# A change to a kernel

A Trainium2 kernel in Tile. Each change is traced through the code before it is run; then its result is given, and at the end why.

## The inputs

From the reference program:

~~~python
D_MODEL = 1024
BATCH = 1
SEQ = 128
DEPTH = 2
DEC_BATCH = 1
DEC_SEQ = 256
PAST_LEN = 128
GRID_W = 64
D_CONV = D_MODEL // 2
CONV_WIDTH = 31
HEAD_DIM = 64
N_HEADS_NA = D_MODEL // 128
D_NA = N_HEADS_NA * HEAD_DIM
WIN_H_MAX = 8
WIN_W = 16
QB_W = 16
KB_W = 2 * WIN_W
ROPE_BASE = 10000.0
Q_BLOCK = 128
D_GM = D_MODEL // 2
GM_CHUNK = 128
GM_GROUPS = 4
GM_CH = D_GM // GM_GROUPS
N_BRANCH = 3
D_IN = 2 * D_CONV + 3 * D_NA + 2 * D_GM + N_BRANCH * D_MODEL
N_EGROUPS = 4
EXP_PER_GROUP = 8
N_EXPERTS = N_EGROUPS * EXP_PER_GROUP
TOP_K = 2
D_EXPERT = D_MODEL // 8
ALPHA = (2 * DEPTH) ** 0.25
BETA = (8 * DEPTH) ** -0.25
LN_EPS = 1e-5
NEG_INF = -1e30
kernel_name = "hybrid_diffusion_conv_natten_gmlp_hmoe_step"
~~~

The reference program's inputs, by name, type and shape:

~~~text
x_prompt: float32 [1, 128, 1024]
x_sample: float32 [1, 256, 1024]
cache_na_k: float32 [1, 2, 128, 8, 64]
cache_na_v: float32 [1, 2, 128, 8, 64]
c: float32 [1, 1024]
c_ctx: float32 [1024]
w_ada: float32 [2, 1024, 6144]
b_ada: float32 [2, 6144]
w_in: float32 [2, 1024, 6656]
conv_dw: float32 [2, 31, 512]
conv_b: float32 [2, 512]
conv_ln_g: float32 [2, 512]
conv_ln_b: float32 [2, 512]
conv_pw: float32 [2, 512, 1024]
na_rpb: float32 [2, 8, 15, 31]
na_out: float32 [2, 512, 1024]
gm_ln_g: float32 [2, 512]
gm_ln_b: float32 [2, 512]
gm_ws: float32 [2, 4, 128, 128]
gm_bs: float32 [2, 4, 128]
gm_out: float32 [2, 512, 1024]
w_o: float32 [2, 1024, 1024]
ln1_g: float32 [2, 1024]
ln1_b: float32 [2, 1024]
rg_w: float32 [2, 1024, 4]
rg_b: float32 [2, 4]
re_w: float32 [2, 4, 1024, 8]
re_b: float32 [2, 4, 8]
moe_w1: float32 [2, 32, 1024, 128]
moe_w3: float32 [2, 32, 1024, 128]
moe_w2: float32 [2, 32, 128, 1024]
ln2_g: float32 [2, 1024]
ln2_b: float32 [2, 1024]
~~~

## The kernel

This version passes the check below. Parts that the changes do not touch are left out, as marked.

~~~python
import math
from contextlib import ExitStack
import numpy as np
import concourse.bass as bass
import concourse.tile as tile
from concourse import mybir
F32 = mybir.dt.float32
F32R = mybir.dt.float32r
BF16 = mybir.dt.bfloat16
I32 = mybir.dt.int32
U32 = mybir.dt.uint32
AF = mybir.ActivationFunctionType
# ... lines 13 to 16 left out
L = 2
D = 1024
NP, NS, T = 128, 256, 384
NT = 3
# ... lines 21 to 23 left out
NQUAD = 8
NHALF = 16
# ... lines 26 to 33 left out
C_ID, C_ONE, C_COS, C_SIN, C_I256, C_TOK, C_I32, C_I4, C_Q, C_Z = 0, 128, 256, 512, 768, 1024, 1032, 1064, 1068, 1100
NCONST = 1101
Q_DW, Q_CB, Q_CG, Q_CBB, Q_RW, Q_RB = 0, 124, 128, 132, 136, 456
NPAR = 496
def make_consts():
# ... lines 39 to 54 left out
    c[:, C_I32:C_I32 + 32] = np.arange(32)[None]
# ... lines 56 to 63 left out
class Kern:
    def __init__(self, ctx, tc, a):
# ... lines 66 to 70 left out
        self.w2_ins = {}
        self.hT_ins = {}
        self.h_ins = {}
    def bank(self, tag, bufs=2):
        return self.psum.tile([128, 512], F32, tag=tag, name="ps_" + tag, bufs=bufs)
    def mm3(self, out, whi, wlo, xhi, xlo, first, last):
        mm = self.nc.tensor.matmul
        mm(out, whi, xhi, start=first, stop=False)
        mm(out, whi, xlo, start=False, stop=False)
        mm(out, wlo, xhi, start=False, stop=last)
    def act(self, out, in_, f, **k):
        return self.nc.scalar.activation(out, in_, f, **k)
    def split(self, hi, lo, x, scale=1.0, eng=None):
        self.act(hi, x, AF.Copy, scale=scale)
        if self.late is not None:
# ... lines 86 to 90 left out
    def rstd(self, out, var):
# ... lines 92 to 94 left out
        self.rstd_ins = nc.gpsimd.tensor_tensor(out, t, self.mhalf, op=ALU.pow).ins
    def step_side(self):
        for g in list(self.side):
            try:
                next(g)
            except StopIteration:
                self.side.remove(g)
    def setup(self):
# ... lines 103 to 106 left out
        self.rawp = P("rawp", bufs=6)
        self.hp = P("hp", bufs=3)
        self.wrp = P("wrp", bufs=3)
# ... lines 110 to 116 left out
        self.con = self.cp.tile([128, NCONST], F32, name="con")
        self.first_dma(self.con[:, 0:C_ONE], a["con"][:, 0:C_ONE])
# ... lines 119 to 123 left out
        c = self.con
# ... lines 125 to 136 left out
        self.m_d = [self.dp.tile([2, 2, 2048], F32, name=f"m_d{l}") for l in range(L)]
    def setup2(self):
        nc, a = self.nc, self.a
        self.first_dma(self.con[:, C_ONE:], a["con"][:, C_ONE:])
# ... lines 141 to 149 left out
    def ada0(self, q):
        nc = self.nc
        ps = self.bank("ms")
# ... lines 153 to 160 left out
    def ada0_end(self, q):
        nc, ps = self.nc, self.adaps
        sb = self.mix.tile([128, 128], F32, tag="tmp", name="adasb", bufs=3)
        self.act(sb, ps[:, 0:128], AF.Copy)
        p2 = self.bank("ms")
        nc.tensor.transpose(p2[:, 0:128], sb, self.ident)
        mT = self.mT[0]
        nc.vector.tensor_tensor(
            mT[:, 0:16, :].rearrange("p (h q r) s -> p q h r s", h=2, r=2)[:, q],
            p2[:, 0:128].rearrange("p (h r x) -> p h r x", h=2, r=2)[:, :, :, 0:2],
            self.bT[:, 0, 0:16].rearrange("p (h q r) -> p q h r", h=2, r=2)[:, q].unsqueeze(3).to_broadcast([128, 2, 2, 2]),
            op=ALU.add)
    def ada(self, l, g):
        nc, a = self.nc, self.a
        ps = self.bank("ms")
        for kp in range(4):
# ... lines 177 to 183 left out
            yield
        sb = self.mix.tile([128, 512], F32, tag="tmp", name="adasb", bufs=3)
        self.act(sb, ps, AF.Copy)
        yield
        p2 = self.bank("ms")
# ... lines 189 to 191 left out
        nc.vector.tensor_tensor(
# ... lines 193 to 195 left out
            .unsqueeze(3).to_broadcast([128, 4, 4, 2]),
# ... lines 197 to 200 left out
        if g > 0:
# ... lines 202 to 206 left out
            for t in range(4):
                nc.gpsimd.dma_start(self.m_d[l][g - 1, :, t * 512:(t + 1) * 512], sb[32 * t:32 * t + 2, :])
        yield
    def fold_ln(self, sc, sh, par, q, name):
        nc = self.nc
        g = par[:, 8 * q:8 * q + 8].unsqueeze(2).to_broadcast([128, 8, 2])
        b = par[:, 8 * q + 8:8 * q + 16].unsqueeze(2).to_broadcast([128, 8, 2])
        o = self.sm.tile([128, 2, 8, 2], F32, tag=name, name=name, bufs=1)
        nc.vector.tensor_tensor(o[:, 0], sc, g, op=ALU.mult)
        nc.vector.tensor_tensor(o[:, 1], sc, b, op=ALU.mult)
        nc.vector.tensor_tensor(o[:, 1], o[:, 1], sh, op=ALU.add)
        return o[:, 0], o[:, 1]
    def run(self, gen):
# ... lines 220 to 225 stand in the diff
            ada = [("a", l, g, kp) for g in (1, 2) for kp in range(4)]
            if l + 1 < L:
                ada += [("a", l + 1, 0, kp) for kp in range(4)]
            for n in range(NPIECE // 4):
# ... lines 230 to 234 left out
                if n >= 1 and ada:
                    o.append(ada.pop(0))
            o += [("e", l, j) for j in range(NHALF)]
        self.order = [(*k, h) for k in o for h in range(2)]
        self.pos = {k: i for i, k in enumerate(self.order)}
        self.loaded = {}
# ... lines 241 to 247 stand in the diff
            if self.chain is not None:
                es.enter_context(self.tc.issue_after(self.chain.ins))
            self.chain = self.nc.sync.dma_start(out, in_)
    def load_first(self):
        a = self.a
        while self.first_loads:
# ... lines 254 to 257 left out
            else:
                h = int(self.first_loads[0][2]) if kind == "a" else n % 4 // 2
                k = ("a", 0, 0, n, h) if kind == "a" else ("w", 0, n // 4, h)
                if k not in self.loaded:
                    if self.nload - self.ndone >= self.NRAW:
                        return
                    self.loaded[k] = self.rawp.tile([128, 2048], F32, tag="raw", name="w_raw")
                    self.nload += 1
                c = slice(0, 2048) if kind == "a" else slice(n % 2 * 1024, (n % 2 + 1) * 1024)
                src = a["wada"][n, h] if kind == "a" else a["wst"][n // 4, h]
                self.first_dma(self.loaded[k][:, c], src[:, c])
            self.first_loads.pop(0)
    def load_to(self, n):
        if self.first_loads:
            return
        while self.nload < min(n, self.limit):
            k = self.order[self.nload]
            if k[0] == "e" and k[2] % 5 >= 3:
                w = self.wx.tile([128, 2048], F32, tag="wx", name="w_x")
            else:
                w = self.rawp.tile([128, 2048], F32, tag="raw", name="w_raw")
# ... lines 279 to 289 stand in the diff
        if j < NHALF and ("2", l, j) not in self.loaded:
            if j % 4 == 3:
                w2 = self.rp.tile([128, 2048], F32, tag="w2", name="w2")
            else:
                w2 = self.wrp.tile([128, 2048], F32, tag="wr", name="w2")
            self.w2_ins[l, j] = self.nc.sync.dma_start(w2, self.a["w2"][l * NHALF + j])
            self.loaded["2", l, j] = w2
    def get(self, k):
        self.load_to(self.pos[k] + 1)
        return self.loaded[k]
# ... lines 300 to 306 stand in the diff
        raw = self.get(("w", l, n // 4, n % 4 // 2))[:, (n % 2) * 1024:(n % 2 + 1) * 1024]
        if l == 0 and 3 <= n < 6:
            w = [self.B.tile([128, 1024], F32R, tag="B", name="wr0") for _ in range(2)]
        elif n >= NPIECE - 2:
            w = self.wx.tile([128, 2, 1024], F32R, tag="wx", name="w_l")
            w = [w[:, 0, :], w[:, 1, :]]
        else:
            w = self.wrp.tile([128, 2, 1024], F32R, tag="wr", name="wr")
            w = [w[:, 0, :], w[:, 1, :]]
        if l > 0 and n < 3:
            with self.tc.issue_after((self.x2_ins, self.h_ins[3], self.h_ins[6])[n].ins):
# ... lines 318 to 321 left out
        if n % 2 == 1:
            if self.late is not None:
# ... lines 324 to 335 left out
    def make_hT(self, l, x, q=None):
# ... lines 337 to 346 left out
        for d in range(8) if q is None else (2 * q, 2 * q + 1):
            ps = self.bank("ms" if l == 0 else ("sc", "tp")[d % 2])
# ... lines 349 to 358 left out
    def start(self, x):
        nc, mT = self.nc, self.mT[0]
        acc = [self.bank(t) for t in ("mm", "mm", "sc", "sc", "tp", "tp")]
# ... lines 362 to 369 left out
        def high(q):
            for d in (2 * q, 2 * q + 1):
                ps = self.bank("ms")
# ... lines 373 to 378 left out
        def low(q):
            for d in (2 * q, 2 * q + 1):
                nc.vector.tensor_tensor(self.hlo[:, d, :], hs.pop(d), self.hhi[:, d, :].bitcast(F32), op=ALU.subtract)
        def warm(n):
            zero = self.mix.tile([128, 512], F32, tag="tmp", name="zero", bufs=3)
            nc.vector.memset(zero, 0.0)
            for _ in range(n):
# ... lines 386 to 390 left out
        def low_part(n):
            for f in late.pop(n):
# ... lines 393 to 395 left out
        with self.tc.manual_schedule(engines={e.engine for e in (nc.tensor, nc.scalar, nc.vector)}):
# ... lines 397 to 399 left out
    def mm_ws(self, w, nk, ndb, rhi, rlo):
        wv = [z.rearrange("p (k c) -> p k c", k=nk) for z in w]
        out = []
        for b in range(ndb):
            ps = self.bank("mm")
# ... lines 405 to 409 left out
    def mm_ts(self, w, kh, ps, xhi, xlo, tiles=range(NT)):
        wv = [z.rearrange("p (k c) -> p k c", k=4) for z in w]
        for i in tiles:
            o = ps[i][:, 0:256]
            for k in range(4):
                kk = kh * 4 + k
                st, en = kh == 0 and k == 0, kh == 1 and k == 3
                mm = self.nc.tensor.matmul
                s = slice(i * 128, (i + 1) * 128)
                mm(o, xhi[:, kk, s], wv[0][:, k, :], start=st, stop=False)
                mm(o, xhi[:, kk, s], wv[1][:, k, :], start=False, stop=False)
                mm(o, xlo[:, kk, s], wv[0][:, k, :], start=False, stop=en)
    def conv(self, l):
# ... lines 423 to 425 left out
        for d in range(4):
            acc = self.mix.tile([128, W], F32, tag="cacc", name="cacc", bufs=1)
            pad = self.pad[:, d, :]
            for j in range(KTAP):
# ... lines 430 to 434 left out
                if j % 4 == 3:
                    yield
# ... lines 437 to 439 left out
            yield
# ... lines 441 to 447 left out
        yield
        mu = self.bank("ms")
# ... lines 450 to 455 left out
        yield
        vr = self.bank("ms")
# ... lines 458 to 461 left out
        nc.gpsimd.tensor_tensor(sd, sd, self.mhalf.to_broadcast([128, NT]), op=ALU.pow)
        yield
# ... lines 464 to 466 left out
        rs = self.bank("ms")[:, :T]
        nc.tensor.matmul(rs, self.one512, dg, start=True, stop=True)
        yield
# ... lines 470 to 473 left out
        for d in range(4):
# ... lines 475 to 482 left out
            yield
        self.br_conv = (hi, lo)
    def gmlp(self, l):
# ... lines 486 to 488 left out
        nc.sync.dma_start(gw[:, 512:1024], a["bs"][l:l + 1, :].to_broadcast([128, 512]))
        gb = self.B.tile([128, 1024], F32, tag="B", name="gmgb")
        nc.sync.dma_start(gb, a["gmgb"][l:l + 1, :].to_broadcast([128, 1024]))
# ... lines 492 to 494 left out
        yield
# ... lines 496 to 502 left out
        yield
        for i in range(NT):
            nc.vector.tensor_scalar(v[:, i, :], v[:, i, :], mv[:, i, 0:1], rs[:, i:i + 1],
                                    op0=ALU.subtract, op1=ALU.mult)
            nc.gpsimd.tensor_tensor(v[:, i, :], v[:, i, :], gb[:, 0:512], op=ALU.mult)
            nc.vector.tensor_tensor(v[:, i, :], v[:, i, :], gb[:, 512:1024], op=ALU.add)
            yield
        hi = self.B.tile([128, 4, T], F32R, tag="B", name="gmhi")
        lo = self.B.tile([128, 4, T], F32R, tag="B", name="gmlo")
        for g in range(4):
            ps = self.bank("ms")
# ... lines 514 to 517 left out
            nc.vector.tensor_tensor(t.rearrange("p (n q) -> p n q", n=NT),
                                    ps[:, :T].rearrange("p (n q) -> p n q", n=NT),
                                    gw[:, 512 + g * 128:512 + (g + 1) * 128].unsqueeze(1).to_broadcast([128, NT, 128]),
# ... lines 521 to 525 left out
    def attn(self, l, j):
# ... lines 527 to 568 left out
        S = []
# ... lines 570 to 617 left out
    def mixer(self, l):
# ... lines 619 to 629 left out
        gates = {}
# ... lines 631 to 655 left out
        for n, it in enumerate(seq):
# ... lines 657 to 740 left out
            elif kind == "p":
# ... lines 742 to 749 left out
                pss = self.mm_ws(w, 4, 2, *self.cur)
# ... lines 751 to 788 left out
    def open_ln1(self, l):
# ... lines 790 to 793 left out
        self.wx = P("wx", bufs=4)
# ... lines 795 to 798 left out
        rows = self.rows = {}
        md = self.m_d[l]
        def load(name, src, pool):
            t = pool.tile([128, 1024], F32, tag=name if pool is self.lp else "row", name=name, bufs=1 if pool is self.lp else 2)
# ... lines 803 to 808 left out
        xs = [self.wx.tile([128, 2, D], F32, tag="wx", name="xs") for _ in range(2)]
        self.xs = [xs[0][:, 0], xs[0][:, 1], xs[1][:, 0]]
        src = a["x"] if l == 0 else self.x_d
        nc.sync.dma_start(xs[0], src[0:256, :].rearrange("(i p) c -> p i c", p=128))
        nc.sync.dma_start(xs[1][:, 0], src[256:T, :])
        g = load("lg", a["ln"][l * 4:l * 4 + 1, :], self.mo)
        b = load("lb", a["ln"][l * 4 + 1:l * 4 + 2, :], self.mo)
        for s in range(2):
            load(f"sc2{s}", md[1, s:s + 1, 0:1024], self.lp)
            load(f"sh2{s}", md[0, s:s + 1, 1024:2048], self.lp)
        for s in range(2):
            sc, sh = rows[f"sc2{s}"], rows[f"sh2{s}"]
# ... lines 821 to 825 left out
    def route_consts(self, l):
        nc, mo, par = self.nc, self.mo, self.par
        mT = self.mT[l]
        G, B = self.fold_ln(mT[:, 32:40, :], mT[:, 24:32, :], self.lnT[:, l, :], 0, "rf")
# ... lines 830 to 832 left out
        for s in range(2):
            tb = self.lp.tile([128, 8, 40], F32, tag="t", name="tb", bufs=2)
            nc.vector.tensor_tensor(self.rwG[:, s], rw, G[:, :, s:s + 1].to_broadcast([128, 8, 40]), op=ALU.mult)
            nc.vector.tensor_tensor(tb, rw, B[:, :, s:s + 1].to_broadcast([128, 8, 40]), op=ALU.mult)
            nc.vector.tensor_reduce(two[:, 0, s, :], self.rwG[:, s].rearrange("p k e -> p e k"), axis=AX.X, op=ALU.add)
            nc.vector.tensor_reduce(two[:, 1, s, :], tb.rearrange("p k e -> p e k"), axis=AX.X, op=ALU.add)
        ps = self.bank("ms")
        nc.tensor.matmul(ps[:, 0:160], self.one512, two.rearrange("p z s e -> p (z s e)"), start=True, stop=True)
        self.S = mo.tile([128, 2, NT, 40], F32, tag="SE", name="S")
        pv = ps[:, 0:160].rearrange("p (z s e) -> p z s e", z=2, s=2)
        for i in range(NT):
            nc.vector.tensor_scalar(self.S[:, :, i, :], pv[:, :, 1 if i == 0 else 0, :], 512.0, None, op0=ALU.mult)
        nc.vector.tensor_tensor(self.S[:, 1], self.S[:, 1], par[:, Q_RB:Q_RB + 40].unsqueeze(1).to_broadcast([128, NT, 40]),
                                op=ALU.add)
    def ln1_part(self, l, cc, ps, i, between=()):
        nc = self.nc
        cs = slice(cc * 256, (cc + 1) * 256)
        g1 = self.rows["g11" if i == 0 else "g10"]
# ... lines 851 to 858 left out
    def logit_tr(self, cc, i, ps):
        nc = self.nc
        if cc == 0 and i == 0:
            self.lg = self.bank("ms")
            self.rT = {}
            nc.tensor.matmul(self.lg[:, 0:120], self.one512, self.cT[:, 0:4, 2:32], start=True, stop=False, skip_group_check=True)
# ... lines 865 to 870 left out
    def logit_mm(self, cc, i):
        rT = self.rT.pop((cc, i))
        for k in range(2):
            self.nc.tensor.matmul(self.lg[:, i * 40:(i + 1) * 40], rT[:, k, :], self.rwG[:, 1 if i == 0 else 0, cc * 2 + k, :],
                                  start=False, stop=False, skip_group_check=True)
    def ln1_tile(self, l, i):
        nc, sm, mo = self.nc, self.sm, self.mo
        if i == 0:
            self.mv1 = sm.tile([128, NT, 2], F32, tag="mv1", name="mv1", bufs=1)
            self.rs1 = mo.tile([128, NT], F32, name="rs1")
            self.nm1 = mo.tile([128, NT], F32, name="nm1")
            self.nmean = mo.tile([128, NT], F32, name="nmean")
        nc.vector.bn_aggr(self.mv1[:, i, :], self.st1[:, i, :, :])
        self.rstd(self.rs1[:, i:i + 1], self.mv1[:, i, 1:2])
        nc.vector.tensor_scalar(self.nmean[:, i:i + 1], self.mv1[:, i, 0:1], -1.0, None, op0=ALU.mult)
    def last_col(self, l, w0, w1):
        nc, rows = self.nc, self.rows
        V, G = nc.vector, nc.gpsimd
# ... lines 889 to 891 left out
        def prod(i, h):
            if h == 0:
                ts[i] = self.bank(("sc", "tp", "mm")[i])
            self.mm_ts((w0, w1)[h], h, ts, self.mhi, self.mlo, (i,))
        def norm(i):
            self.act(t[i], self.r[:, i, :], AF.Identity, scale=self.rs1[:, i:i + 1], bias=self.nm1[:, i:i + 1])
        def nmul(i):
            G.tensor_tensor(self.nm1[:, i:i + 1], self.nmean[:, i:i + 1], self.rs1[:, i:i + 1], op=ALU.mult)
        def gain(eng, i, z=slice(0, D)):
            eng.tensor_tensor(t[i][:, z], t[i][:, z], rows["sc20"][:, z], op=ALU.mult)
        def bias(eng, i, z=slice(0, D)):
            eng.tensor_tensor(t[i][:, z], t[i][:, z], rows["sh20"][:, z], op=ALU.add)
# ... lines 904 to 907 left out
        with self.tc.manual_schedule(engines={e.engine for e in (V, G, nc.scalar, nc.tensor)}):
# ... lines 909 to 915 left out
            V.scalar_tensor_tensor(t[0], self.r[:, 0, :], self.nmean[:, 0:1], rows["sc21"], op0=ALU.add, op1=ALU.mult)
# ... lines 917 to 923 left out
            V.scalar_tensor_tensor(t[0], t[0], self.rs1[:, 0:1], rows["sh21"], op0=ALU.mult, op1=ALU.add)
# ... lines 925 to 931 left out
            self.logit = self.mo.tile([128, NT, 40], F32, name="logits")
# ... lines 933 to 951 left out
            t[2] = rows["g11"]
# ... lines 953 to 958 left out
            self.route(l, self.logit[:, :, 8:40])
            self.oh0 = self.onehot(0)
# ... lines 961 to 966 left out
    def warm(self, n):
        ps = self.bank("mm")
        for _ in range(n):
            self.nc.tensor.matmul(ps[:, 0:256], self.ident, self.con[:, 0:256], start=True, stop=True)
    def logits(self, i, step):
        V = self.nc.vector
        t = self.logit[:, i, :]
        if step == 0:
            V.scalar_tensor_tensor(t, self.S[:, 0, i, :], self.nmean[:, i:i + 1], self.lg[:, i * 40:(i + 1) * 40], op0=ALU.mult, op1=ALU.add)
        else:
            V.scalar_tensor_tensor(t, t, self.rs1[:, i:i + 1], self.S[:, 1, i, :], op0=ALU.mult, op1=ALU.add)
    def top(self, i):
        self.nc.vector.max(self.m8[:, i, :], self.logit[:, i, 0:8])
    def top_index(self, i):
        self.nc.vector.max_index(self.i8[:, i, :], self.m8[:, i, :], self.logit[:, i, 0:8])
    def route(self, l, el):
        nc, sm, mo = self.nc, self.sm, self.mo
        S = lambda name, shape, dt=F32: mo.tile([128, *shape], dt, name=name)
        N6 = 2 * NT
        m8, i8 = self.m8, self.i8
        lpt = lambda name, shape: self.lp.tile([128, *shape], F32, name=name)
        e8, j8 = S("e8", (NT, 8)), S("j8", (NT, 8), U32)
        gi = i8[:, :, 0]
        pen = lpt("pen", (NT, 4))
        nc.vector.tensor_tensor(pen, self.con[:, C_I4:C_I4 + 4].unsqueeze(1).to_broadcast([128, NT, 4]),
                                gi.unsqueeze(2).to_broadcast([128, NT, 4]), op=ALU.not_equal)
        em = lpt("em", (NT, 32))
        nc.vector.scalar_tensor_tensor(em.rearrange("p i (g e) -> p i g e", g=4),
                                       pen.unsqueeze(3).to_broadcast([128, NT, 4, 8]), NEG,
# ... lines 996 to 1002 left out
        nc.vector.tensor_tensor(E, self.con[:, C_I32:C_I32 + NE].unsqueeze(1).unsqueeze(1).to_broadcast([128, NT, 2, NE]),
                                ei.unsqueeze(3).to_broadcast([128, NT, 2, NE]), op=ALU.is_equal)
        Eb = S("Eb", (NT, NE), BF16)
        self.Eb_ins = nc.vector.tensor_tensor(Eb, E[:, :, 0, :], E[:, :, 1, :], op=ALU.add)
        pc = self.bank("ms")
# ... lines 1008 to 1015 left out
        nc.vector.tensor_tensor(pr, pc[:, 0:96].rearrange("p (i e) -> p i e", i=NT).unsqueeze(2).to_broadcast([128, NT, 2, NE]),
                                E, op=ALU.mult)
        self.rank = rank = S("rank", (NT, 2))
        nc.vector.tensor_reduce(rank.rearrange("p i c -> p (i c)"), pr.rearrange("p i c e -> p (i c) e"), axis=AX.X, op=ALU.add)
        self.sid = sid = S("sid", (NT, 2))
        ovf = S("ovf", (NT, 2))
        self.ovf_ins = nc.vector.tensor_scalar(ovf, rank, float(CAP), BIG, op0=ALU.is_ge, op1=ALU.mult)
        nc.vector.scalar_tensor_tensor(sid, ei, float(CAP), rank, op0=ALU.mult, op1=ALU.add)
        nc.vector.tensor_tensor(sid, sid, ovf, op=ALU.add)
        self.pc, self.m8, self.e8 = pc, m8, e8
# ... lines 1026 to 1036 stand in the diff
        with self.tc.issue_after(self.evac_ins.ins):
            self.act(ex, ex, AF.Exp)
        self.act(S("dum", (1,)), ex[:, 0, 0:1], AF.Silu)
        se = S("se", (NT, 2))
        nc.vector.tensor_reduce(se[:, :, 0], ex[:, :, 0:4], axis=AX.X, op=ALU.add)
        nc.vector.tensor_reduce(se[:, :, 1], ex[:, :, 4:6], axis=AX.X, op=ALU.add)
        nc.vector.reciprocal(se, se)
        nc.vector.tensor_tensor(se[:, :, 0], se[:, :, 0], se[:, :, 1], op=ALU.mult)
        self.W = S("W", (NT, 2))
        nc.vector.tensor_tensor(self.W, ex[:, :, 4:6], se[:, :, 0:1].to_broadcast([128, NT, 2]), op=ALU.mult)
    def second(self):
# ... lines 1048 to 1053 stand in the diff
        nb = S("nb", (NQUAD, 4))
        nc.gpsimd.memset(nb, 0.0)
        V.tensor_copy(nb[:, :, 1:4], full[:, :, 0:3])
        V.tensor_tensor(nb[:, :, 2:4], nb[:, :, 2:4], full[:, :, 0:2], op=ALU.add)
        V.tensor_tensor(nb[:, :, 3:4], nb[:, :, 3:4], full[:, :, 0:1], op=ALU.add)
        tb = S("tbl", (2, NE))
        t0 = tb[:, 0].rearrange("p (q e) -> p q e", e=4)
        V.tensor_scalar(t0, nb, 2.0, BIG, op0=ALU.is_ge, op1=ALU.mult)
        V.scalar_tensor_tensor(t0, nb, float(CAP), t0, op0=ALU.mult, op1=ALU.add)
        V.scalar_tensor_tensor(tb[:, 1], tb[:, 0], float(-CAP), self.con[:, C_Q:C_Q + NE], op0=ALU.add, op1=ALU.add)
        V.tensor_scalar(tb[:, 0], tb[:, 0], float(-CAP), None, op0=ALU.add)
        E6 = self.E.rearrange("p i c e -> p (i c) e")
        pr = self.ep.tile([128, 2, N6, NE], F32, tag="ys2", name="pr2", bufs=1)
        V.tensor_tensor(pr, E6.unsqueeze(1).to_broadcast([128, 2, N6, NE]), tb.unsqueeze(2).to_broadcast([128, 2, N6, NE]), op=ALU.mult)
        self.sB = sB = S("sB", (2, N6))
        V.tensor_reduce(sB.rearrange("p z n -> p (z n)"), pr.rearrange("p z n e -> p (z n) e"), axis=AX.X, op=ALU.add)
        rank = self.rank.rearrange("p i c -> p (i c)")
        m = S("m", (2, N6))
        V.tensor_scalar(m[:, 0], rank, float(CAP), BIG, op0=ALU.is_lt, op1=ALU.mult)
        V.tensor_scalar(m[:, 1], rank, float(2 * CAP), BIG, op0=ALU.is_ge, op1=ALU.mult)
        V.tensor_tensor(m[:, 0], m[:, 0], rank, op=ALU.add)
        V.tensor_tensor(m[:, 0], m[:, 0], m[:, 1], op=ALU.add)
        V.tensor_tensor(sB, sB, m[:, 0:1].to_broadcast([128, 2, N6]), op=ALU.add)
        for J in range(2):
            V.tensor_scalar(self.sidj[:, 4 + J, :], sB[:, 1], -256.0 * J, None, op0=ALU.add)
        w = S("wh", (2, NQUAD, 4))
        for i in range(2):
            V.scalar_tensor_tensor(w[:, i], nb, float(i), full, op0=ALU.is_equal, op1=ALU.mult)
        V.tensor_tensor(w, w, self.con[:, C_I4:C_I4 + 4].unsqueeze(1).unsqueeze(1).to_broadcast([128, 2, NQUAD, 4]), op=ALU.mult)
        wi = S("wi", (NQUAD, 2))
        V.tensor_reduce(wi.rearrange("p q i -> p i q"), w, axis=AX.X, op=ALU.add)
        self.who = S("who", (NQUAD, 2), I32)
        V.tensor_copy(self.who, wi)
        V.tensor_scalar(w[:, 0], nb, 2.0, float(CAP), op0=ALU.is_ge, op1=ALU.mult)
        V.tensor_tensor(w[:, 0], w[:, 0], cnt, op=ALU.add)
        self.most = S("most", (1,), I32)
        V.tensor_reduce(self.most, w[:, 0].rearrange("p q e -> p (q e)"), axis=AX.X, op=ALU.max)
    def slots(self):
        nc, mo, ep = self.nc, self.mo, self.ep
        N6 = 2 * NT
        RO = ep.tile([128, 2, N6, 128], F32R, tag="xT", name="RO", bufs=2)
        V = ep.tile([128, N6, 3 * NE], F32R, tag="ys", name="V", bufs=2)
        rank = self.rank.rearrange("p i c -> p (i c)")
        i64 = self.con[:, C_I256:C_I256 + 64]
        nc.vector.tensor_tensor(RO[:, 0].rearrange("p n (t r) -> p n t r", t=4),
                                i64[:, 0:32].unsqueeze(1).unsqueeze(1).to_broadcast([128, N6, 4, 32]),
                                rank.unsqueeze(2).unsqueeze(3).to_broadcast([128, N6, 4, 32]), op=ALU.is_equal)
        for z in range(2):
            nc.vector.tensor_tensor(RO[:, 1].rearrange("p n (i z r) -> p n i z r", i=2, z=2)[:, :, :, z, :],
                                    i64.rearrange("p (i r) -> p i r", i=2).unsqueeze(1).to_broadcast([128, N6, 2, 32]),
                                    self.sB[:, 0].unsqueeze(2).unsqueeze(3).to_broadcast([128, N6, 2, 32]), op=ALU.is_equal)
        E6 = self.E.rearrange("p i c e -> p (i c) e")
        nc.vector.tensor_tensor(V[:, :, 0:NE], E6,
                                self.con[:, C_TOK:C_TOK + N6].unsqueeze(2).to_broadcast([128, N6, NE]), op=ALU.mult)
        EW = ep.tile([128, N6, NE], F32, tag="ys", name="EW", bufs=2)
        nc.vector.tensor_tensor(EW, E6, self.W.rearrange("p i c -> p (i c)").unsqueeze(2).to_broadcast([128, N6, NE]),
# ... lines 1110 to 1112 left out
        ps = self.bank("ms")
        for z in range(2):
            for n in range(N6):
                nc.tensor.matmul(ps[:, z * 96:z * 96 + 96], RO[:, z, n, :], V[:, n, :], start=n == 0, stop=n == N6 - 1)
        sl = mo.tile([128, 6 * NE], F32, name="sl")
        nc.vector.tensor_copy(sl, ps[:, 0:6 * NE])
        val = mo.tile([128, 2, NQUAD], F32, name="val")
        gate = self.gate = mo.tile([128, 2, NQUAD], F32, name="gate")
# ... lines 1121 to 1125 left out
        red = mo.tile([128, 3, NQUAD], F32, name="red")
# ... lines 1127 to 1129 left out
        zc = self.con[:, C_Z:C_Z + 1]
        self.tokf = tokf = mo.tile([128, 2, 3], F32, name="tokf")
        ends = val[:, :, NQUAD - 1]
# ... lines 1133 to 1138 left out
        c2 = mo.tile([128, 2, NQUAD], F32, name="c2")
        z = mo.tile([128, 2, NQUAD], F32, name="z")
# ... lines 1141 to 1143 left out
        self.dst = mo.tile([128, 2, NQUAD], I32, name="dst")
        nc.vector.tensor_tensor(val, val, z, op=ALU.add)
        nc.vector.tensor_copy(self.dst[:, 0, :], val[:, 0, :])
        nc.vector.scalar_tensor_tensor(self.dst[:, 1, :], val[:, 1, :], 2.0, zc.to_broadcast([128, NQUAD]), op0=ALU.mult, op1=ALU.add)
    def onehot(self, J):
        nc = self.nc
        iota = self.con[:, C_I256:C_I256 + 256]
        oh = self.ohp.tile([128, NT, 256], F32R, tag="oh", name="oh", bufs=1)
        sj = self.sidj[:, J, :] if J else self.sid.rearrange("p i c -> p (i c)")
# ... lines 1153 to 1155 left out
                                                         op0=ALU.is_equal, op1=ALU.add)
        if J == 0:
            self.oh0_ins = self.oh_ins
        return oh
# ... lines 1160 to 1165 stand in the diff
        def evac(xT, z, ps):
            o = xT[:, z * 2:z * 2 + 2, :].rearrange("p d t -> p (d t)")
            if z % 2 == 0:
                self.evac_ins = self.act(o, ps, AF.Copy)
            else:
                nc.vector.tensor_copy(o, ps)
        def slot_rows(J):
            tag, bufs = ("xT", 2) if J < 4 else ("xB", 1)
            return ep.tile([128, 8, 256], F32, tag=tag, name=tag, bufs=bufs)
# ... lines 1175 to 1180 stand in the diff
                    d = z * 2 + d2
                    n = 0
                    for i in range(NT):
                        for t in (self.thi, self.tlo):
                            nc.tensor.matmul(ps[:, d2 * 256:(d2 + 1) * 256], t[:, i, d * 128:(d + 1) * 128], oh[:, i, :],
# ... lines 1186 to 1192 stand in the diff
            def mm(i, t, ds, first, last):
                for d in ds:
                    nc.tensor.matmul(ps[d // 2][:, d % 2 * 256:(d % 2 + 1) * 256], t[:, i, d * 128:(d + 1) * 128], oh[:, i, :],
                                     start=first and d % 2 == 0, stop=last and d % 2 == 1, skip_group_check=True)
            for n, (i, t) in enumerate(((0, self.thi), (1, self.thi), (0, self.tlo), (1, self.tlo))):
                mm(i, t, range(8), n == 0, False)
            mm(2, self.thi, range(8), False, False)
            mm(2, self.tlo, range(8), False, True)
            for z in range(4):
                evac(xT, z, ps[z])
            return xT
        def weights(q, kq):
            return self.get(("e", l, 2 * q + kq // 2, kq % 2)).rearrange("p (e k c) -> p e k c", e=4, k=2)
        def copies(w, who, n):
            hv = ep.tile([128, 2, 512], F32, tag="hv", name="hv", bufs=2)
            for i in range(2):
                src = w[:, bass.ds(who[i], 1)].rearrange("p o k c -> p (o k c)")
                if (n + i) % 3 == 2:
                    self.act(hv[:, i, :], src, AF.Copy)
                else:
                    nc.vector.tensor_copy(hv[:, i, :], src)
            return hv
        def up_first(ps, q, kq, xT):
            w = weights(q, kq)
            for kk in range(2):
                k = 2 * kq + kk
                for e in range(4):
                    c = q % 2 * 128 + e * 32
                    nc.tensor.matmul(ps[e * 32:(e + 1) * 32, 0:256], xT[:, k, c:c + 32], w[:, e, kk, :],
                                     start=k == 0, stop=k == 7, skip_group_check=True)
        def up_second(ps, q, kq, xB, who):
            hv = copies(weights(q, kq), who, kq).rearrange("p i (k c) -> p i k c", k=2)
            for kk in range(2):
                k = 2 * kq + kk
                for t in range(4):
                    i, h = t // 2, t % 2
                    c = q % 4 * 64 + i * 32
                    nc.tensor.matmul(ps[t * 32:(t + 1) * 32, 256:384], xB[:, k, c:c + 32], hv[:, i, kk, h * 128:(h + 1) * 128],
                                     start=False, stop=k == 7, skip_group_check=True)
            self.done()
        def hidden(ps):
            pv = ps[:, 0:384].rearrange("p (h m f) -> p h m f", h=3, m=2)
# ... lines 1235 to 1240 stand in the diff
                nc.tensor.matmul(pt[h * 64:(h + 1) * 64, 128:192].rearrange("p (i r) -> p i r", i=2), hid[:, 2, :], ident4[:, :, h, :],
                                 start=True, stop=True)
            hT = ep.tile([128, 192], F32, tag="hidT", name="hidT", bufs=2)
            nc.vector.tensor_copy(hT, pt[:, 0:192])
            return hT
        def down_mm(q, hT, who, tag="sc"):
            hv = []
            for z in range(2):
                w2 = self.loaded["2", l, 2 * q + z].rearrange("p (e c) -> p e c", e=4)
                po = self.bank(tag)
                for e in range(4):
                    nc.tensor.matmul(po[e * 32:(e + 1) * 32, :], hT[:, e * 32:(e + 1) * 32], w2[:, e, :], start=True, stop=True)
                hv.append(copies(w2.unsqueeze(2), who, z))
                yield po, z
            po = self.bank(tag)
            for z in range(2):
                for t in range(4):
                    i, h = t // 2, t % 2
                    nc.tensor.matmul(po[t * 32:(t + 1) * 32, z * 256:(z + 1) * 256], hT[:, 128 + i * 32:160 + i * 32],
                                     hv[z][:, i, h * 256:(h + 1) * 256], start=True, stop=True)
            yield po, 2
        def scatter(view, rows, dst, n):
            ins = nc.gpsimd.indirect_dma_start(
                out=view, out_offset=bass.IndirectOffsetOnAxis(ap=dst, axis=0),
                in_=rows, in_offset=None, bounds_check=n - 1, oob_is_err=False)
# ... lines 1266 to 1271 stand in the diff
            for po, z in down_mm(q, hT, who):
                if z == 0:
                    self.act(yv[:, :, 0, :], po.rearrange("p (h c) -> p h c", h=2), AF.Copy, scale=self.gate[:, 0, q:q + 1])
                elif z == 1:
                    nc.vector.tensor_scalar(yv[:, :, 1, :], po.rearrange("p (h c) -> p h c", h=2), self.gate[:, 0, q:q + 1], None, op0=ALU.mult)
                    scatter(self.y_d, ys, self.dst[:, 0, q:q + 1], 2 * T)
                else:
                    y2 = ep.tile([128, 512], F32, tag="ys2", name="ys2", bufs=1)
                    self.act(y2, po, AF.Copy, scale=self.gate[:, 1, q:q + 1])
                    scatter(self.y_d.rearrange("t (h c) -> (t h) c", h=2), y2, self.dst[:, 1, q:q + 1], 4 * T)
            for z in range(2):
                self.load_w2(l, 2 * q + z + 4)
        def down_keep(q, hT, who):
            ys = ep.tile([128, 2, D], F32R, tag="xT", name="ysk", bufs=2)
            y2 = ep.tile([128, 2, 512], F32R, tag="ys", name="ysk2", bufs=2)
            yv = ys.rearrange("p n (h z c) -> p n h z c", h=2, z=2)
            for po, z in down_mm(q, hT, who):
                g = self.gate[:, z // 2, q:q + 1]
                if z < 2:
                    hi, lo, src = yv[:, 0, :, z, :], yv[:, 1, :, z, :], po.rearrange("p (h c) -> p h c", h=2)
                else:
                    hi, lo, src = y2[:, 0, :], y2[:, 1, :], po
                self.act(hi, src, AF.Copy, scale=g)
# ... lines 1295 to 1331 stand in the diff
        o12 = self.ohp.tile([128, 2, T], F32R, tag="oh", name="oT", bufs=1)
        oT = [o0, o12[:, 0, :], o12[:, 1, :]]
        for k in range(3):
            nc.vector.tensor_scalar(oT[k][:, 0:256], iota, self.tokf[:, 0, k:k + 1], None, op0=ALU.is_equal)
            nc.vector.tensor_scalar(oT[k][:, 256:T], iota[:, 0:128], self.tokf[:, 1, k:k + 1], None, op0=ALU.is_equal)
        ys, y2 = down_keep(q, hT, who[q])
        ps = [[self.bank(("tp", "mm", "sc")[i]) for z in range(2)] for i in range(NT)]
        with tc.manual_schedule(engines={nc.tensor.engine}):
            for i in range(NT):
                for z in range(2):
                    c = slice(i * 128, (i + 1) * 128)
                    for n in range(2):
                        nc.tensor.matmul(ps[i][z], oT[0][:, c], ys[:, n, z * 512:(z + 1) * 512], start=n == 0, stop=False)
                    for n in range(2):
# ... lines 1346 to 1362 stand in the diff
        with tc.If(most > 2 * CAP):
            wo = self.wrp.tile([128, 2048], F32, tag="wr", name="wo")
            part = lambda c, n: wo[:, c:c + NT * n].rearrange("p (i e) -> p i e", i=NT)
            ix, gw = part(512, NE).bitcast(I32), part(640, NE)
            ixc, gwc, ov = part(768, 4).bitcast(I32), part(780, 4), wo[:, 792:794]
            for i in range(NT):
# ... lines 1369 to 1371 left out
                tok = self.con[:, C_TOK + 2 * i:C_TOK + 2 * i + 1]
# ... lines 1373 to 1382 left out
            t01 = ep.tile([128, 2, D], F32, tag="xT", name="t01", bufs=2)
            t2 = ep.tile([128, 2, D], F32, tag="xT", name="t2", bufs=2)
            tT = [t01[:, 0, :], t01[:, 1, :], t2[:, 0, :]]
            for i in range(NT):
                t = t2[:, 1, :]
                nc.vector.tensor_tensor(t, self.thi[:, i, :].bitcast(F32), self.tlo[:, i, :].bitcast(F32), op=ALU.add)
                for d in range(8):
                    ps = self.bank("tp")
                    nc.tensor.transpose(ps[:, 0:128], t[:, d * 128:(d + 1) * 128], self.ident)
                    nc.vector.tensor_copy(tT[i][:, d * 128:(d + 1) * 128], ps[:, 0:128])
            with tc.For_i(0, NQUAD, 1) as it:
                nc.vector.tensor_copy(ixc, ix[:, :, bass.ds(it * 4, 4)])
                nc.vector.tensor_copy(gwc, gw[:, :, bass.ds(it * 4, 4)])
                w = [self.wx.tile([128, 2048], F32, tag="wx", name="w_ov") for _ in range(4)]
                for h in range(4):
                    nc.sync.dma_start(w[h], a["w13"][bass.ds(it * 2 + (l * NHALF + h // 2), 1), h % 2].rearrange("o p c -> p (o c)"))
                w2 = [self.rawp.tile([128, 2048], F32, tag="raw", name="w2_ov") for _ in range(2)]
                for z in range(2):
                    nc.sync.dma_start(w2[z], a["w2"][bass.ds(it * 2 + (l * NHALF + z), 1)].rearrange("o p c -> p (o c)"))
                for e in range(4):
                    for i in range(NT):
                        ps = self.bank("mm")
# ... lines 1405 to 1409 left out
                        hid = ep.tile([128, 2, 64], F32, tag="hid", name="hidov", bufs=1)
                        self.act(hid, pv[:, :, 0, :], AF.Silu)
                        nc.vector.tensor_tensor(hid, hid, pv[:, :, 1, :], op=ALU.mult)
                        pt = self.bank("ms")
                        nc.tensor.transpose(pt[:, 0:128], hid.rearrange("p h f -> p (h f)"), self.ident)
                        hT = wo[:, 256:384]
                        nc.vector.tensor_copy(hT, pt[:, 0:128])
                        yo = wo[:, 1024:1024 + D]
                        yv = yo.rearrange("p (h z c) -> p h z c", h=2, z=2)
                        for z in range(2):
                            po = self.bank("sc")
                            nc.tensor.matmul(po, hT, w2[z][:, e * 512:(e + 1) * 512], start=True, stop=True)
# ... lines 1422 to 1429 left out
            t = self.rawp.tile([128, 2, D], F32, tag="raw", name="yy")
            nc.sync.dma_start(t, self.y_d.rearrange("(c t) d -> t c d", c=2)[i * 128:(i + 1) * 128])
            self.yy.append(t)
    def ln2(self, l, ps):
        nc, a, sm = self.nc, self.a, self.sm
        V, G = nc.vector, nc.gpsimd
        x2 = self.hp.tile([128, NT, D], F32, tag="H", name="x2")
        last = l == L - 1
        yy, rows = self.yy, self.rows
        Z = [slice(0, 512), slice(512, 1024)]
        st = [sm.tile([128, 6], F32, tag="st2", name="st2", bufs=3) for _ in range(NT)]
# ... lines 1441 to 1447 left out
        def mul(i, z):
            V.tensor_tensor(r[i][:, Z[z]], ps[i][z], rows["g20"][:, Z[z]], op=ALU.mult)
# ... lines 1450 to 1462 left out
        def end1(i):
            V.scalar_tensor_tensor(r[i], r[i], nm[i], rows["l2g"], op0=ALU.add, op1=ALU.mult)
        def end2(i):
            for z in Z:
                V.scalar_tensor_tensor(r[i][:, z], r[i][:, z], rs[i], rows["l2b"][:, z], op0=ALU.mult, op1=ALU.add)
                out(i, z)
        with self.tc.manual_schedule(engines={e.engine for e in (V, G, nc.scalar, nc.tensor)}):
            pair(G, 0, 1)
            with self.tc.issue_after(self.lo_ins.ins):
# ... lines 1472 to 1474 left out
            V.tensor_tensor(r[0], r[0], rows["g21"], op=ALU.mult)
# ... lines 1476 to 1479 left out
            with self.tc.issue_after(self.comb_ins.ins):
# ... lines 1481 to 1496 left out
            if last:
                G.tensor_tensor(r[0], r[0], rows["l2g"], op=ALU.mult)
# ... lines 1499 to 1502 left out
                for z in (1, 0):
                    G.tensor_tensor(r[0][:, Z[z]], r[0][:, Z[z]], rows["l2b"][:, Z[z]], op=ALU.add)
# ... lines 1505 to 1511 left out
        self.load_to(self.ndone + self.NRAW)
        return x2
    def spill(self, l, x):
        nc, a = self.nc, self.a
        rows = []
        for k in (2, 3):
            t = self.B.tile([128, D], F32, tag="B", name=f"l2{k}")
            nc.sync.dma_start(t, a["ln"][l * 4 + k:l * 4 + k + 1, :].to_broadcast([128, D]))
            rows.append(t)
        with self.tc.issue_after(self.lo_ins.ins):
            for i in range(NT):
                nc.gpsimd.tensor_tensor(x[:, i, :], x[:, i, :], rows[0], op=ALU.mult)
                nc.gpsimd.tensor_tensor(x[:, i, :], x[:, i, :], rows[1], op=ALU.add)
                nc.gpsimd.dma_start(self.x_d[i * 128:(i + 1) * 128, :], x[:, i, :])
    def moe(self, l):
# ... lines 1527 to 1532 left out
        self.ep = st.enter_context(tc.tile_pool(name=f"ep{l}", bufs=1, reuse_waits="tile"))
        ps = self.experts(l)
        if l == L - 1:
            t = self.rawp.tile([128, 2, D], F32, tag="raw", name="l2")
            for k, name in enumerate(("l2g", "l2b")):
                self.rows[name] = t[:, k, :]
                nc.sync.dma_start(t[:, k, :], a["ln"][l * 4 + 2 + k:l * 4 + 3 + k, :].to_broadcast([128, D]))
        else:
            self.limit = self.pos["w", l + 1, 0, 1] + 1
            self.load_to(self.limit)
# ... lines 1543 to 1564 left out
def layout(inp):
# ... lines 1566 to 1571 left out
    o["con"], o["tri"] = make_consts()
# ... lines 1573 to 1690 left out
~~~

## The check

Each version is built for the chip and then run in the instruction-level simulator with its race detector on. The run must end, and the outputs must be finite and agree with the reference within bounds. A version can fail by a data race, a semaphore race, a deadlock, NaN or inf, wrong values, a read of memory that it has not written, or a refusal by the build. The simulator fills memory that was never written with NaN and refuses most reads of bytes that still belong to an earlier tile. Tile gives a tile its slot at its first write; tiles of one tag take their slots in the order in which the code first writes them, while other ready work may be reordered; a deadlock over slots is found when the kernel is built.

## Change 1, to the kernel above

~~~diff
--- before.py
+++ after.py
@@ -220,6 +220,7 @@
         for _ in gen:
             pass
     NRAW = 6
+    ahead = NRAW
     def start_stream(self):
         o = []
         for l in range(L):
@@ -241,7 +242,6 @@
         self.nload = 0
         self.ndone = 0
         self.limit = self.pos["w", 1, 0, 0]
-        self.last_load = None
         self.prepped = {}
     def first_dma(self, out, in_):
         with ExitStack() as es:
@@ -279,11 +279,7 @@
             src = {"a": lambda: self.a["wada"][(k[1] * 3 + k[2]) * 4 + k[3], k[4]],
                    "w": lambda: self.a["wst"][k[1] * (NPIECE // 4) + k[2], k[3]],
                    "e": lambda: self.a["w13"][k[1] * NHALF + k[2], k[3]]}[k[0]]()
-            if k[0] == "e" and k[2] >= NHALF - 2:
-                with self.tc.issue_after(self.w2_ins[k[1], NHALF - 3].ins):
-                    self.nc.sync.dma_start(w, src)
-            else:
-                self.last_load = self.nc.sync.dma_start(w, src)
+            self.nc.sync.dma_start(w, src)
             self.loaded[k] = w
             self.nload += 1
     def load_w2(self, l, j):
@@ -300,7 +296,7 @@
     def done(self):
         self.ndone += 1
         self.load_first()
-        self.load_to(self.ndone + self.NRAW)
+        self.load_to(self.ndone + self.ahead)
     def prep(self, l, n):
         if n >= NPIECE or (l, n) in self.prepped:
             return
@@ -1026,11 +1022,6 @@
     def gates(self, lg):
         nc, mo, pc, m8, e8 = self.nc, self.mo, self.pc, self.m8, self.e8
         S = lambda name, shape, dt=F32: mo.tile([128, *shape], dt, name=name)
-        sid, N6 = self.sid, 2 * NT
-        self.sidj = S("sidj", (8, N6))
-        self.sidj_ins = nc.vector.scalar_tensor_tensor(self.sidj, self.con[:, C_I32:C_I32 + 8].unsqueeze(2).to_broadcast([128, 8, N6]),
-                                       -256.0, sid.rearrange("p i c -> p (i c)").unsqueeze(1).to_broadcast([128, 8, N6]),
-                                       op0=ALU.mult, op1=ALU.add)
         ex = S("ex", (NT, 6))
         nc.vector.tensor_tensor(ex[:, :, 0:4], lg[:, :, 0:4], m8[:, :, 0:1].to_broadcast([128, NT, 4]), op=ALU.subtract)
         nc.vector.tensor_tensor(ex[:, :, 4:6], e8[:, :, 0:2], e8[:, :, 0:1].to_broadcast([128, NT, 2]), op=ALU.subtract)
@@ -1048,6 +1039,9 @@
         nc, mo, V = self.nc, self.mo, self.nc.vector
         S = lambda name, shape, dt=F32: mo.tile([128, *shape], dt, name=name)
         N6 = 2 * NT
+        self.sidj = S("sidj", (6, N6))
+        V.scalar_tensor_tensor(self.sidj[:, 0:4], self.con[:, C_I32:C_I32 + 4].unsqueeze(2).to_broadcast([128, 4, N6]), -256.0,
+                               self.sid.rearrange("p i c -> p (i c)").unsqueeze(1).to_broadcast([128, 4, N6]), op0=ALU.mult, op1=ALU.add)
         cnt = self.pc[:, 96:128].rearrange("p (q e) -> p q e", e=4)
         full = S("full", (NQUAD, 4))
         V.tensor_scalar(full, cnt, float(CAP), None, op0=ALU.is_gt)
@@ -1160,6 +1154,7 @@
     def experts(self, l):
         nc, mo, ep, tc = self.nc, self.mo, self.ep, self.tc
         scat = []
+        aff = self.affine(l, scat)
         iota = self.con[:, C_I256:C_I256 + 256]
         ident4 = self.ident.rearrange("p (i z r) -> p i z r", i=2, z=2)
         engines = [nc.vector.engine, nc.scalar.engine]
@@ -1175,6 +1170,7 @@
         def gather(J):
             oh = self.onehot(J)
             xT = slot_rows(J)
+            yield xT
             for z in range(4):
                 ps = self.bank("tp")
                 for d2 in range(2):
@@ -1186,7 +1182,7 @@
                                              start=n == 0, stop=n == 5)
                             n += 1
                 evac(xT, z, ps)
-            return xT
+                yield
         def gather0(oh):
             xT = slot_rows(0)
             ps = [self.bank(("tp", "sc")[z % 2]) for z in range(4)]
@@ -1235,6 +1231,8 @@
             hid = ep.tile([128, 3, 64], F32, tag="hid", name="hid", bufs=1)
             self.act(hid, pv[:, :, 0, :], AF.Silu)
             nc.vector.tensor_tensor(hid, hid, pv[:, :, 1, :], op=ALU.mult)
+            return hid
+        def hidden_T(hid):
             pt = self.bank("ms")
             nc.tensor.transpose(pt[:, 0:128], hid[:, 0:2, :].rearrange("p h f -> p (h f)"), self.ident)
             for h in range(2):
@@ -1266,6 +1264,7 @@
             for o in scat:
                 tc.declare_no_dep(ins.ins, o.ins, reason="rows of other slots")
             scat.append(ins)
+            next(aff, None)
         def down(q, hT, who):
             ys = ep.tile([128, D], F32, tag="ys", name="ys", bufs=2)
             yv = ys.rearrange("p (h z c) -> p h z c", h=2, z=2)
@@ -1295,37 +1294,53 @@
                 self.lo_ins = nc.vector.scalar_tensor_tensor(lo, src, g, hi.bitcast(F32), op0=ALU.mult, op1=ALU.subtract)
             return ys, y2
         self.load_w2(l, 3)
-        xT = gather0(self.oh0)
-        self.gates(self.logit)
-        with tc.issue_after(self.oh0_ins.ins):
-            self.second()
-        _, who = nc.values_load_multi_w_load_instructions(
-            self.who[0:1].rearrange("p q i -> p (q i)"), engines=engines, min_val=0, max_val=3,
-            skip_runtime_bounds_check_because="a place among four, worked out as one")
-        who = [who[2 * q:2 * q + 2] for q in range(NQUAD)]
-        self.slots()
-        xB = gather(4)
-        for q in range(NQUAD - 1):
-            ps = self.bank("mm")
+        self.ahead = self.NRAW + 4
+        self.load_to(self.ndone + self.ahead)
+        with tc.manual_schedule(engines={nc.tensor.engine}):
+            xT = gather0(self.oh0)
+            with tc.issue_after(self.oh0_ins.ins):
+                self.second()
+            _, who = nc.values_load_multi_w_load_instructions(
+                self.who[0:1].rearrange("p q i -> p (q i)"), engines=engines, min_val=0, max_val=3,
+                skip_runtime_bounds_check_because="a place among four, worked out as one")
+            who = [who[2 * q:2 * q + 2] for q in range(NQUAD)]
+            gb = gather(4)
+            xB = next(gb)
+            self.gates(self.logit)
+            pss = [self.bank("mm") for _ in range(2)]
+            for q in range(2):
+                for kq in range(4):
+                    up_first(pss[q], q, kq, xT)
+            self.run(gb)
             for kq in range(4):
-                up_first(ps, q, kq, xT)
-                up_second(ps, q, kq, xB, who[q])
-            hT = hidden(ps)
-            if q % 2 == 0:
-                nx = gather(q // 2 + 1) if q < 6 else None
-            else:
-                xT = nx
-            if q == 3:
-                xB = gather(5)
-            down(q, hT, who[q])
-            if q == 0:
-                self.affine(l, scat[0])
-        q = NQUAD - 1
-        ps = self.bank("mm")
-        for kq in range(4):
-            up_first(ps, q, kq, xT)
-            up_second(ps, q, kq, xB, who[q])
-        hT = hidden(ps)
+                up_second(pss[0], 0, kq, xB, who[0])
+            hid = hidden(pss[0])
+            self.slots()
+            g, hT, fill = None, {}, None
+            for q in range(NQUAD):
+                if q % 2 == 0 and q < NQUAD - 2:
+                    g = gather(q // 2 + 1)
+                    nx = next(g)
+                if q > 0:
+                    ps = pss[1] if q == 1 else self.bank("mm")
+                    for kq in range(4):
+                        if q > 1:
+                            up_first(ps, q, kq, xT)
+                        up_second(ps, q, kq, xB, who[q])
+                    hid = hidden(ps)
+                    if q == 3:
+                        gb = gather(5)
+                        xB = next(gb)
+                        self.run(gb)
+                    down(q - 1, hT.pop(q - 1), who[q - 1])
+                hT[q] = hidden_T(hid)
+                if g is not None:
+                    for _ in range(2):
+                        next(g)
+                    if q % 2 == 1:
+                        xT, g = nx, None
+            q, hT = NQUAD - 1, hT.pop(NQUAD - 1)
+        self.ahead = self.NRAW
         self.overflow(l)
         self.load_yy(l)
         o0 = ep.tile([128, T], F32R, tag="hv", name="oT0", bufs=2)
@@ -1346,17 +1361,20 @@
                         self.comb_ins = nc.tensor.matmul(ps[i][z], oT[1 + z][:, c], y2[:, n, :], start=False, stop=n == 1 and i == 0)
         return ps
     def affine(self, l, scat):
-        nc, a, md = self.nc, self.a, self.m_d[l]
-        with self.tc.issue_after(scat.ins):
-            for i in range(NT):
-                nc.gpsimd.tensor_scalar(self.r[:, i, :], self.r[:, i, :], self.nmean[:, i:i + 1], self.rs1[:, i:i + 1],
-                                        op0=ALU.add, op1=ALU.mult)
-                nc.gpsimd.tensor_tensor(self.r[:, i, :], self.r[:, i, :], self.rows["lg"], op=ALU.mult)
-                nc.gpsimd.tensor_tensor(self.r[:, i, :], self.r[:, i, :], self.rows["lb"], op=ALU.add)
+        nc, md, rows = self.nc, self.m_d[l], self.rows
+        for i in range(NT):
+            r = self.r[:, i, :]
+            for k in range(3):
+                with self.tc.issue_after(scat[-1].ins):
+                    if k == 0:
+                        nc.gpsimd.tensor_scalar(r, r, self.nmean[:, i:i + 1], self.rs1[:, i:i + 1], op0=ALU.add, op1=ALU.mult)
+                    else:
+                        nc.gpsimd.tensor_tensor(r, r, rows["lg" if k == 1 else "lb"], op=ALU.mult if k == 1 else ALU.add)
+                yield
         for s in range(2):
             t = self.mo.tile([128, D], F32, tag="row", name=f"g2{s}", bufs=2)
             nc.sync.dma_start(t, md[1, s:s + 1, 1024:2048].to_broadcast([128, D]))
-            self.rows[f"g2{s}"] = t
+            rows[f"g2{s}"] = t
     def overflow(self, l):
         nc, a, mo, ep, tc = self.nc, self.a, self.mo, self.ep, self.tc
         most = nc.values_load(self.most[0:1, 0:1], min_val=0, max_val=T + CAP)
~~~

### Trace

1. Hunks, in order.
 - `ahead = NRAW`: a class attribute, 6.
 - `self.last_load = None` removed, with the assignment in `load_to`. The `issue_after(self.w2_ins[...])` on the last two expert loads also goes, so every load is a plain `self.nc.sync.dma_start(w, src)`.
 - `done` loads to `self.ndone + self.ahead`.
 - `sidj` moves from `gates` (8 rows) to `second` (6 rows, pool `mo`); `sidj_ins` goes.
 - `experts` creates the generator `aff`; `gather` becomes a generator (tags `oh`, `xT`/`xB`, banks `tp`); `hidden` is cut into `hidden` and `hidden_T` (tags `hid`, `hidT`, bank `ms`); the scatter helper steps `aff`.
 - The main loop is rewritten under `manual_schedule(engines={nc.tensor.engine})`: `up_first` of two quads first, `down` one quad late, gathers two bank groups at a time.
 - `affine` is a generator of single GpSimd instructions.

2. Loads ahead. `self.ahead = self.NRAW + 4` is 10. `up_first` of quads 0 and 1 reads 8 pieces before any `done()`, which stands in `up_second`. Pieces go j = 0, 1, 2 (6 pieces) to `raw`, and j = 3, 4 (`k[2] % 5 >= 3`, 4 pieces) to `wx` with `bufs=4`. `NRAW` is 6, matching `P("rawp", bufs=6)`. So 10 outstanding pieces are exactly 6 + 4 slots. After quad 0's four `done()` calls the target is 14, whose four new pieces are j = 5 and 6 in `raw`, and quad 0 has freed j = 0 and 1. The counts close for the first trips. `self.ahead = self.NRAW` restores the value at the end.

3. Are `last_load` or `sidj_ins` read elsewhere? No printed line of the new code reads either. Any reader would be in a left-out line (for instance 1153 to 1155), and nothing is concluded about that.

4. Is `sidj` written before use? `onehot(0)` takes `self.sid`. `second()` now writes rows 0:4 by `V.scalar_tensor_tensor(self.sidj[:, 0:4], ...)` and rows 4 and 5 by `self.sidj[:, 4 + J, :]` for J in 0, 1. `gather(4)`, `gather(1..3)` and `gather(5)` read rows 4, 1 to 3 and 5, all after `second()`. Six rows suffice. The operands are SBUF tiles on VectorE, as before.

5. `gates` after `second`: does `second` need what `gates` writes? It reads `pc`, `sid`, `rank` and `E`, all set in `route`. `slots` needs `self.W`, written by `gates`, and `slots` is called later. `gates` reads `self.evac_ins`, which `gather0` has set. This closes.

6. `affine`: `next(aff, None)` follows `scat.append(ins)`, so `scat[-1]` exists. It yields 9 times, and the tenth `next` loads rows `g20`/`g21`. `down` runs for q = 0 to 6 with two scatters each, 14 calls, so the generator ends. This closes.

7. Gather trips. The first `next(g)` runs `onehot(J)` and `slot_rows(J)` and yields `xT`. Each later `next` issues one z group and yields. Quads 0 and 1 take two groups each, so z = 0..3 end at quad 1 and `xT, g = nx, None` follows. `gather(1)`, `(2)` and `(3)` start at quads 0, 2 and 4, serving quads 2-3, 4-5 and 6-7. `self.run(gb)` drains four groups. Data indices close.

8. Slots for `oh`. The line is `oh = self.ohp.tile([128, NT, 256], F32R, tag="oh", name="oh", bufs=1)`: one slot for all one-hot tiles. Are two one-hot tiles ever alive together?
 - oh0: last read in `gather0`, before oh4 is written.
 - oh4: read wholly in `self.run(gb)` before quad 0's `gather(1)` begins.
 - oh1: z = 0, 1 at quad 0 and z = 2, 3 at quad 1; nothing else takes `oh` between them.
 - oh2: written at quad 2, where the two `next(g)` issue z = 0, 1. Its z = 2, 3 are left for the end of quad 3.
 - Quad 3: the code runs `up_first`/`up_second`, `hidden`, then `if q == 3: gb = gather(5); xB = next(gb); self.run(gb)`, then `down(2, ...)`, `hidden_T`, and only then `for _ in range(2): next(g)`.
 So oh5 is requested while oh2 still has 24 matmuls to come (2 groups × 2 columns × 3 tiles × hi and lo).

9. Can those 24 matmuls move ahead of oh5's first write? oh5's VectorE write needs the only `oh` slot, free only after every access of oh2, including z = 2, 3 of `gather(2)`. Those are TensorE instructions, and the whole loop is in `manual_schedule(engines={nc.tensor.engine})`, so TensorE keeps code order: `gather(5)`'s matmuls stand before them. `gather(5)`'s matmuls read oh5. The cycle is: oh5 write → oh2 release → `gather(2)` z = 2 → `gather(5)` z = 0 → oh5 write.
 The bank tag alone points the same way. `gather(5)`'s four `tp` tiles come before `gather(2)`'s z = 2 tile in code order, and tiles of one tag are first written in code order. The cycle therefore does not rest on the manual schedule only.

10. Could the old order have met it? Before, `gather(2)` ran to its end within quad 2, with all four z groups inside one call, so oh2 was dead before `gather(5)` at quad 3. The split into halves is what makes oh2 and oh5 overlap.

11. Other tags. `xB` has one buffer; xB4's last reads are quad 3's `up_second`, ahead of `gather(5)`, so it closes. `xT` has two: xT0 is read last by `up_first` of quad 1, before `slots` writes RO. `gather(1)` takes xT0's slot and `gather(2)` RO's slot, so these close. `hidT` has two buffers, and `down(q - 1)` precedes `hidden_T(hid)`, so `hidT` closes; `hid` is read last by `hidden_T(hid)`, before the next trip's `hidden(ps)`, so it closes too. `mm` holds `pss[0]` and `pss[1]`; quad 2 reuses the first after `hidden`. `ms`: `slots` and `hidden_T` follow the reads of `pc` in `second`.

12. PSUM flags: quad 1's `up_first` runs in `pss[1]` while `pss[0]` is open, but each is a separate bank, and the Trainium skill says clearing by a first matmul covers only its own 2 KiB bank. `up_first` keeps `start=k == 0` on each 32-partition group, and `up_second` follows with `start=False` in the same bank onto columns whose bits are clear. This closes.

13. Weighing. Loads, `sidj`, `affine`, banks and the other tags close on the printed lines. The one fault is the single `oh` slot at quad 3, where a half-finished `gather(2)` is overtaken by a complete `gather(5)`. It does not depend on timing or data, arises already for layer 0, and is a slot cycle, which is found when the kernel is built. The forecast is a deadlock.

Verdict before the run: it deadlocks (chance of passing: 4 in 100).

### Result

The version deadlocked.

~~~text
DeadlockException: Deadlock detected!
Tile g20_5325 (needed by I-5326, InstDMACopy from kernel.py::1376) is waiting for a slot of tag 'row' of pool 'mo0' (bufs=2); all of that tag's slots are held by lb_3487, lg_3485.
Tile w_x_5060 (needed by I-5061, InstDMACopy from kernel.py::282) is waiting for a slot of tag 'wx' of pool 'wx0' (bufs=4); all of that tag's slots are held by w_x_4538, w_x_4551, w_x_4660, w_x_4681.
Tile oh_4892 (needed by I-4893, InstTensorScalarPtr from kernel.py::1148) is waiting for a slot of tag 'oh' (without tag= or offset=, a tile's tag is its name) of pool 'mo0' (bufs=1); all of that tag's slots are held by oh_4632.
Tile w2_4994 (needed by I-4995, InstDMACopy from kernel.py::291) is waiting for a slot of tag 'wr' of pool 'wrp' (bufs=3); all of that tag's slots are held by w2_4594, w2_4596, w2_4766.
Tile w2_5168 (needed by I-5169, InstDMACopy from kernel.py::291) is waiting for a slot of tag 'w2' (without tag= or offset=, a tile's tag is its name) of pool 'rp0' (bufs=1); all of that tag's slots are held by w2_4768.
Tile w_raw_5224 (needed by I-5225, InstDMACopy from kernel.py::282) is waiting for a slot of tag 'raw' of pool 'rawp' (bufs=6); all of that tag's slots are held by w_raw_4702, w_raw_4723, w_raw_4824, w_raw_4845, w_raw_4866, w_raw_4887.
Tile hv_5049 (needed by I-5050, InstTensorCopy from kernel.py::1209) is waiting for a slot of tag 'hv' (without tag= or offset=, a tile's tag is its name) of pool 'ep0' (bufs=2); all of that tag's slots are held by hv_4962, hv_4971.
If the tiles on a line above must be live at the same time, raise bufs= for their tag or give some of them another tag.
  line 1703, in kernel: build(nc, arrays)
  line 1695, in build: with tile.TileContext(nc, schedule_with_timeline_sim=True) as tc, ExitStack() as ctx:
~~~

## Trying a fix

Steps 8 and 9 found it: oh_4892, the one-hot of `gather(5)`, waits for the one slot of `oh`, held by oh_4632 of `gather(2)`. The repair must put `gather(2)`'s last two groups before `gather(5)`, still ahead of quad 4's `up_second`.

~~~diff
--- before.py
+++ after.py
@@ -1329,8 +1329,4 @@
                         up_second(ps, q, kq, xB, who[q])
                     hid = hidden(ps)
-                    if q == 3:
-                        gb = gather(5)
-                        xB = next(gb)
-                        self.run(gb)
                     down(q - 1, hT.pop(q - 1), who[q - 1])
                 hT[q] = hidden_T(hid)
@@ -1340,4 +1336,8 @@
                     if q % 2 == 1:
                         xT, g = nx, None
+                if q == 3:
+                    gb = gather(5)
+                    xB = next(gb)
+                    self.run(gb)
             q, hT = NQUAD - 1, hT.pop(NQUAD - 1)
         self.ahead = self.NRAW
~~~

At the end of quad 3 all reads of oh2 precede oh5's write, and oh5 is read out before `gather(3)` at quad 4. The last reads of xB4 stand earlier too, so `xB` frees. Pieces ten apart share a tag, so the 6 + 4 load slots keep closing; `w2`, `hv` and `row` waits look like followers. The first deadlock may hide a fault in quads 4 to 7, the combine or layer 1; that risk is moderate. Chance of passing: 84 in 100.

The patched version passed the check.

The run confirms that the order at quad 3 was the fault. It does not test the following waits one by one, and the patched version was not run on a chip. The patch cures the fault: `gather(2)` now ends before `gather(5)` asks for the slot. It gives up `gather(5)`'s place between `hidden` and `down(2)`. The word "must" above the patch is too strong: untested, `bufs=2` on `oh` would also break the cycle, if the space for a second slot were first freed.

## Why change 1 failed

The rule that decides the case: the one slot of a one-slot tag is free only after its tile's last reader, and that reader must not be queued behind readers of the tile that waits for the slot. It comes from the check's text, the code and the message. In the passing kernel before the change, `gather(2)` ran all four groups in one call at quad 2, which kept its tile and that of `gather(5)` apart.

On a chip. The build stops while the instructions are being ordered, so no program exists and nothing reaches a chip.

The trace in hindsight. The forecast was right. Steps 8 and 9 decided it, and they hold. One count in step 1 is false: `k[2] >= NHALF - 2` covers j = 14 and 15 with two halves each, so four expert loads of a layer lose their `issue_after`, not two; the forecast does not rest on it. Step 3 left readers of `last_load` and `sidj_ins` to left-out lines. The patched version, which keeps those removals and the 10-piece look-ahead, passed, and that settles for the check this doubt and the ones on loads, `sidj` and `affine`. The message shows stalled loads too; they were a consequence of the `oh` cycle, since the patch changes only the place of `gather(5)` and the build then completes.

To carry over. When a gather is split into a generator whose pieces are issued across loop trips, list for each tag which tiles are unfinished when the next tile of that tag is written, including special trips such as `if q == 3`. If they hold all the tag's slots and their remaining readers are held behind readers of the new tile, by a manual schedule or by the order of first writes of another tag such as `tp`, the build deadlocks.
